# A change to a kernel

A Trainium2 kernel in raw Bass. Each change is traced through the code before it is run; then its result is given, and at the end why.

## The inputs

From the reference program:

~~~python
D_MODEL = 1024
BATCH = 1
SEQ = 512
DEPTH = 2
DEC_BATCH = 8
DEC_SEQ = 1
PAST_LEN = 2048
PAGE_SIZE = 128
N_MIXERS = 2
N_NSA_LAYERS = (DEPTH + 1) // 2
N_GLA_LAYERS = DEPTH // 2
NSA_HEADS = 16
NSA_HEAD_DIM = D_MODEL // NSA_HEADS
NSA_KV_HEADS = 4
NSA_GROUP = NSA_HEADS // NSA_KV_HEADS
NSA_Q_COLS = NSA_HEADS * NSA_HEAD_DIM
NSA_KV_COLS = 2 * NSA_KV_HEADS * NSA_HEAD_DIM
NSA_GATE_OFF = NSA_Q_COLS + 3 * NSA_KV_COLS
NSA_PROJ = NSA_GATE_OFF + 3 * NSA_HEADS
CMP_BLK = 64
SEL_BLK = 64
N_SEL = 16
WINDOW = 512
WIN_Q_BLK = 128
SEL_Q_BLK = 32
ATTN_SCALE = NSA_HEAD_DIM ** -0.5
ROPE_THETA = 10000.0
NEG_INF = -1e30
SEL_FORCE = 1e4
GLA_HEADS = 4
GLA_DK = D_MODEL // 2
GLA_DV = D_MODEL
GLA_DK_HEAD = GLA_DK // GLA_HEADS
GLA_DV_HEAD = GLA_DV // GLA_HEADS
GLA_RANK = 16
GLA_TAU = 16.0
GLA_CHUNK = 32
GLA_SCALE = GLA_DK_HEAD ** -0.5
GLA_PROJ = 2 * GLA_DK + 2 * GLA_DV + GLA_RANK
D_FF = -(-8 * D_MODEL // (3 * 256)) * 256
DN_ALPHA = (2.0 * DEPTH) ** 0.25
~~~

The reference program's inputs, by name, type and shape:

~~~text
x_prompt: float32 [1, 512, 1024]
x_sample: float32 [8, 1, 1024]
cache_cmp_kv: float32 [1, 160, 128, 2, 4, 64]
cache_slc_kv: float32 [1, 160, 128, 2, 4, 64]
cache_win_kv: float32 [1, 8, 512, 2, 4, 64]
state_gla: float32 [1, 8, 4, 128, 256]
page_table: int32 [8, 16]
nsa_w_in: float32 [1, 1024, 2608]
nsa_b_gate: float32 [1, 48]
nsa_pe_cmp: float32 [1, 64, 2, 64]
nsa_w_cmp1: float32 [1, 64, 2, 64, 64]
nsa_w_cmp2: float32 [1, 2, 64, 64]
nsa_w_out: float32 [1, 1024, 1024]
gla_w_in: float32 [1, 1024, 3088]
gla_w_gate2: float32 [1, 16, 512]
gla_b_gate2: float32 [1, 512]
gla_norm_g: float32 [1, 1024]
gla_w_out: float32 [1, 1024, 1024]
ffn_w_gu: float32 [2, 1024, 5632]
ffn_w_down: float32 [2, 2816, 1024]
ln_g: float32 [2, 2, 1024]
ln_b: float32 [2, 2, 1024]
~~~

## The kernel

This version passes the check below. Parts that the changes do not touch are left out, as marked.

~~~python
from collections import namedtuple
from contextlib import ExitStack
import numpy as np
import concourse.bass as bass
from concourse import mybir
ALU = mybir.AluOpType
ACT = mybir.ActivationFunctionType
AX = mybir.AxisListType
F32 = mybir.dt.float32
F32R = mybir.dt.float32r
I32 = mybir.dt.int32
BF16 = mybir.dt.bfloat16
# ... lines 13 to 16 left out
SEQ = 512
# ... lines 18 to 21 left out
ROWS = [P] * TILES + [NB]
# ... lines 23 to 26 left out
HEADS = 16
G = 4
R = 4
# ... lines 30 to 38 left out
DFF = 2816
FT = DFF // P
ALPHA = 4.0 ** 0.25
EPS = 1e-5
GH = 4
CH = 32
LOADS = 8
GLA_TAU = 16.0
VEC_B, VEC_N, VEC_Z = 32, 64, 72
VECS = VEC_Z + 4
GSCALE = 128 ** -0.5
SBUF_END = 229344
MOVE = 7
QB, SUBP, DEPTH, SP_B, VB_SP = 4, 2, 3, 3, 8
class Chain:
    def __init__(self, eng, sem):
        self.eng, self.sem, self.n = eng, sem, 0
    def step(self, ins):
        self.n += 1
        ins.then_inc(self.sem, 1)
        self.eng.wait_ge(self.sem, self.n)
class Semaphores:
    def __init__(self, nc):
        self.nc, self.all = nc, []
    def new(self, name):
        self.all.append(self.nc.alloc_semaphore(name))
        return self.all[-1]
    def recycle(self):
        self.nc.clear_and_free_semaphores(self.all)
        self.nc.all_engine_barrier()
        self.all = []
# ... lines 70 to 76 stand in the diff
def phase_project(nc, io, ps, xT, X, S, cst):
    RAWS, SLOTS = RAW, 3
    SPREAD0, FIRST = 5, 6
    NT = len(ROWS)
    QT = HEADS // 2
    BR = ("slc", "win", "cmp")
    W = io["nsa_w_in"][0].rearrange("(k p) n -> p k n", p=P)
    Wq = W[:, :, 0:HEADS * D].rearrange("p k (j a r d) -> p k j a r d", j=2, a=2, r=R)
    KV0 = {"cmp": 1024, "slc": 1536, "win": 2048}
    NU = QT + 4 * len(BR)
    ROPED = list(range(QT)) + [QT, QT + 1, QT + 4, QT + 5]
    NATURAL = {QT + 6: 0, QT + 10: 1}
    with ExitStack() as ctx:
        def sb(name, shape, dt=F32):
            return ctx.enter_context(nc.sbuf_tensor(name, shape, dt))
        def sem(name):
            return cst["sems"].new(name)
        raw = cst["raw"]
        high, low = sb("pw_high", [P, SLOTS, KT, P], F32R), sb("pw_low", [P, SLOTS, KT, P], F32R)
        kvT = sb("kvT", [P, 4, NTOK])
        rope = nc.alloc_sbuf_tensor_at("ropeT", [P, 4, NTOK], F32, offset=S["rows_at"])
        swap = sb("swap", [P, P])
        by_sin, by_cos = (nc.alloc_sbuf_tensor_at("by_" + n, [P, 2, NTOK], F32, offset=S["rows_at"] + (16 + 8 * i) * NTOK)
                          for i, n in enumerate(("sin", "cos")))
        LATE = -(-32 * NTOK // 1024)
        w1, pt = S["w1"], S["pt"]
        bg = sb("b_gate", [P, 48])
        gpre = sb("gpre", [P, NT, 48])
        slck, wink = sb("slck", [P, NT, 256]), sb("wink", [P, NT, 256])
        xn = nc.alloc_sbuf_tensor_at("xn", [P, NT, D_MODEL], F32, offset=S["naturals_at"])
        x_in = [sem("x_in%d" % t) for t in range(NT)]
# ... lines 108 to 130 left out
        def arrived(u):
# ... lines 132 to 138 left out
        def take_natural(copy, br, t, done):
            n = br * NT + t
            for a, dst in enumerate(natural(br)):
                ins = copy(dst[0:ROWS[t], t, :], ps[0:ROWS[t], 6 + n % 2, a * 256:a * 256 + 256])
            ins.then_inc(done, 1)
        def first_page(sp, m):
            page = sp.value_load(pt[0:1, m:m + 1], min_val=0, max_val=N_POOL - 1)
            sp.dma_start(S["rows0"][:, m].rearrange("p g d -> p (g d)"),
                         io["cache_cmp"][0].rearrange("n t a g d -> n t a (g d)")[bass.ds(page, 1), :, 0, :]
                         .rearrange("n t x -> (n t) x")).then_inc(cst["rows0_in"], 16)
        @block.sync
        def _(sp):
# ... lines 151 to 176 left out
            for br in range(3):
# ... lines 178 to 181 left out
                for a, src in enumerate(natural(br)):
# ... lines 183 to 189 left out
        def _(pool):
# ... lines 191 to 198 left out
            def x_low(n):
                t, hf = n // 2, n % 2
                pool.wait_ge(xh_done, n + 1)
                part = (slice(None), slice(4 * hf, 4 * hf + 4), slice(t * P, t * P + ROWS[t]))
                nc.gpsimd.tensor_tensor(X[1][part], xT[part], X[0][part].bitcast(F32), ALU.subtract).then_inc(xl_done, 1)
# ... lines 204 to 211 left out
            for u in range(NU):
                if u + SLOTS < NU:
                    take_low(u + SLOTS)
                if u in ROPED:
                    i = ROPED.index(u)
# ... lines 217 to 223 left out
        def _(pe):
# ... lines 225 to 260 left out
            for u in range(NU):
# ... lines 262 to 275 left out
                if u - 1 in ROPED:
                    swap_halves(ROPED.index(u - 1))
                if u in NATURAL:
                    turn(NATURAL[u])
            pe.wait_ge(w_in[NU % RAWS], arrived(NU))
# ... lines 281 to 287 left out
        @block.scalar
        def _(act):
            def round_high(u):
                if u >= SLOTS:
                    act.wait_ge(proj_done, u - SLOTS + 1)
                act.wait_ge(w_in[u % RAWS], arrived(u))
                nc.scalar.copy(high[:, u % SLOTS], raw[:, u % RAWS]).then_inc(high_done, 1)
            def naturals(br):
                for t in (1, 3):
                    act.wait_ge(nat_done, br * NT + t + 1)
                    take_natural(nc.scalar.copy, br, t, nat_act)
            for n in range(2 * NT):
                t, hf = n // 2, n % 2
                if n == FIRST:
                    round_high(0)
                act.wait_ge(xT_done, n + 1)
                part = (slice(None), slice(4 * hf, 4 * hf + 4), slice(t * P, t * P + ROWS[t]))
                nc.scalar.copy(X[0][part], xT[part]).then_inc(xh_done, 1)
            for u in range(1, SLOTS):
                round_high(u)
            for u in range(NU):
                if u in NATURAL:
                    naturals(NATURAL[u])
                act.wait_ge(proj_done, u + 1)
                b, f = (u - QT) // 4, (u - QT) % 4
                if b >= 1 and f < 2:
                    act.wait_ge(rope_done, QT + 2 * (b - 1) + f + 1)
                if b >= 1 and f >= 2:
                    act.wait_ge(nat_done, NT * b)
                nc.scalar.copy(halves(target(u)), ps[:, 2 * (u % 2):2 * (u % 2) + 2, 0:HALF]).then_inc(raw_done, 1)
                if u + SLOTS < NU:
# ... lines 319 to 328 stand in the diff
            nc.scalar.activation(S["gates"][:, 0:TILES, :], gpre[:, 0:TILES, :], ACT.Sigmoid).then_inc(gate_done, 1)
            nc.scalar.activation(S["gates"][0:NB, TILES, :], gpre[0:NB, TILES, :], ACT.Sigmoid).then_inc(gate_done, 1)
            naturals(2)
        @block.vector
        def _(dve):
            for n in range(2 * NT):
                t, hf = n // 2, n % 2
                dve.wait_ge(xtr_done, n + 1)
                src = ps[:, 4 + n % 4, :].rearrange("p (k t) -> p k t", k=4)[:, :, 0:ROWS[t]]
                nc.vector.tensor_copy(xT[:, hf * 4:hf * 4 + 4, t * P:t * P + ROWS[t]], src).then_inc(xT_done, 1)
            dve.wait_ge(tab_in, 48)
            def naturals(br):
                for t in (0, 2, 4):
                    dve.wait_ge(nat_done, br * NT + t + 1)
                    take_natural(nc.vector.tensor_copy, br, t, nat_dve)
            def rotate(i):
                dve.wait_ge(swap_done, i + 1)
                if i >= 2:
                    dve.wait_ge(rope_done, i - 1)
                nc.vector.tensor_tensor(halves(by_sin[:, i % 2]), ps[:, 4:6, 0:HALF], halves(rope[:, 1 if i < QT else 3]),
                                        ALU.mult).then_inc(sin_done, 1)
                dve.wait_ge(sin_done, i + 1)
                dve.wait_ge(cos_done, i + 1)
                nc.vector.tensor_tensor(roped(ROPED[i]), by_sin[:, i % 2], by_cos[:, i % 2], ALU.add).then_inc(rope_done, 1)
            for u in range(NU):
                if u - 1 in ROPED:
                    rotate(ROPED.index(u - 1))
                if u in NATURAL:
                    naturals(NATURAL[u])
            dve.wait_ge(gate_mm, 1)
            pg = ps[:, 0, 0:NT * 48].rearrange("p (t n) -> p t n", n=48)
            nc.vector.tensor_tensor(gpre[:, 0:TILES, :], pg[:, 0:TILES, :], bg[:].unsqueeze(1).to_broadcast([P, TILES, 48]),
                                    ALU.add).then_inc(gate_pre, 1)
            nc.vector.tensor_tensor(gpre[0:NB, TILES, :], pg[0:NB, TILES, :], bg[0:NB, :], ALU.add).then_inc(gate_pre, 1)
            naturals(2)
            dve.wait_ge(rope_done, len(ROPED))
            dve.wait_ge(raw_done, QT)
            dve.wait_ge(qz_zero, 1)
            for a in range(2):
                own = slice(64 * a, 64 * a + 64)
                q = S["qT"][own, :, SEQ:NTOK].rearrange("p (j r) b -> p j r b", j=2)
                for u in range(2):
                    dst = S["qs"][64 * u:64 * u + 64].rearrange("p b (j a r) -> p a j r b", j=2, a=2)[:, a]
                    for j in range(2):
                        nc.vector.tensor_copy(dst[:, j], q[:, j])
                for j in range(2):
                    h0 = 8 * j + 4 * a
                    nc.vector.tensor_copy(S["qz"][own, j, :, h0:h0 + 4].rearrange("p b r -> p r b"),
                                          S["qrT"][own, 4 * j:4 * j + 4, SEQ:NTOK])
            for br in range(2):
                nc.vector.tensor_copy(S["knew"][:, br], S["kT"][:, br, :, SEQ:NTOK])
def phase_compress(nc, io, ps, S, cst):
    QP, SHARE = ROW_UNIT, ROW_SHARE
    PARTS = NB * PAGES // QP
    EXTRA = TILES
    COLS = QP * G
    XC = EXTRA * G
    NALL = NB * PAGES * G + XC
# ... lines 387 to 394 stand in the diff
    def taken(n):
        return COLS + XC * (n in EX)
    with ExitStack() as ctx:
        def sb(name, shape, dt=F32):
            return ctx.enter_context(nc.sbuf_tensor(name, shape, dt))
        def sem(name):
            return cst["sems"].new(name)
        rows = (S["rows0"], sb("rows", [P, QP, G, D]))
        flat = [nc.alloc_sbuf_tensor_at("flat%d" % i, [P, 2, CD, WIDE], F32, offset=S["xT_at"] + 8 * CD * WIDE * i)
                for i in range(RING - 1)] + [sb("flat%d" % (RING - 1), [P, 2, CD, WIDE])]
        w1 = S["w1"]
        w2 = sb("w2", [P, D])
        hid = nc.alloc_sbuf_tensor_at("hid", [P, 2, NALL], F32, offset=cst["raw_at"])
        pe_bias = sb("pe_bias", [P, 2])
        pt = S["pt"]
        MAXC = COLS + XC
# ... lines 411 to 420 stand in the diff
        mx, sm = sb("mx_p", [P, NP4]), sb("sm_p", [P, NP4])
        sp_, vp = S["p_cmp"], S["vp"]
        vch = sem("p2_vchain")
        kp_zero, sT_done, sT_ready = sem("kp_zero"), sem("sT_done"), sem("sT_ready")
        ckx_ready, kp_ready, vp_done, vp_ready, s_done, s_taken, e_ready, e_done = (
            sem(n) for n in ("ckx_ready", "kp_ready", "vp_done", "vp_ready", "s_prompt", "s_taken", "shifted_prompt",
# ... lines 427 to 438 stand in the diff
            if n % 2 and n + 1 < len(UN):
                S["next_pages"][by] = row_pages(eng, S, (n + 1) // 2, by)
        def rows_there(eng, n):
# ... lines 442 to 453 stand in the diff
            if n in EX:
                for f in range(2):
                    src = S["cmpn"][:, 0:TILES, c * G * D:(c + 1) * G * D].rearrange("p t (g e) -> p e t g", g=G)
                    copy(dst[:, f, :, COLS:COLS + XC].rearrange("p e (t g) -> p e t g", g=G),
                         src[:, f * (D // 2) + CD * j:f * (D // 2) + CD * (j + 1)])
                copy(dst[:, :, :, PEC], S["pe_cmp"][:, c].rearrange("p (f e) -> p f e", f=2)[:, :, CD * j:CD * (j + 1)])
            src = rows[n % 2][:].rearrange("p s g (f e) -> p f e (s g)", f=2)
            copy(dst[:, :, :, 0:COLS], src[:, :, CD * j:CD * (j + 1), :]).then_inc(done, 1)
# ... lines 462 to 468 stand in the diff
                sp.dma_start(S[name][:], io[name + "_tab"]).then_inc(cst["att_tab"], 16)
# ... lines 470 to 477 stand in the diff
                c = UN[n][0]
                own = slice(64 * c, 64 * c + 64)
                act.wait_ge(pre_done, n + 1)
                if n >= 1:
# ... lines 482 to 505 stand in the diff
            sigmoid(len(UN) - 1)
        @block.vector
        def _(dve):
            ch = Chain(dve, vch)
            s4 = sp_[:].rearrange("p (t h) n -> p t h n", t=TILES)
            def new_keys():
                dve.wait_ge(ckx_done, 1)
                dve.wait_ge(kp_zero, 1)
                for c in range(2):
                    nc.vector.tensor_copy(S["ckT"][:, c, NALL - XC:NALL], ps[:, 6 + c, 0:XC]).then_inc(ckx_ready, 1)
                dve.wait_ge(ckx_ready, 2)
                for dup in range(2):
                    for hf in range(2):
                        src = S["ckT"][64 * hf:64 * hf + 64, 0, NALL - XC:NALL].rearrange("p (t j a) -> p a j t", j=2, a=2)[:, dup]
                        dst = kp[64 * dup:64 * dup + 64, :, 0:NPB].rearrange("p j (t u) -> p j t u", u=2)[:, :, :, hf]
                        nc.vector.tensor_copy(dst, src).then_inc(kp_ready, 1)
            def new_values():
                dve.wait_ge(vp_done, 1)
                nc.vector.tensor_copy(vp[:], ps[0:TILES * G, 7, P:2 * P]).then_inc(vp_ready, 1)
            def shift_scores():
                dve.wait_ge(pm_in, 16 * 2)
                dve.wait_ge(s_done, 1)
                for t in range(TILES):
                    src = ps[:, 4 + t, :].rearrange("p (h n) -> p h n", h=HEADS)[:, :, 0:NPB]
                    nc.vector.tensor_tensor(s4[:, t], src, S["pm_add"][:, t, :].unsqueeze(1).to_broadcast([P, HEADS, NPB]),
                                            ALU.add).then_inc(s_taken, 1)
                dve.wait_ge(s_taken, TILES)
                ch.step(nc.vector.tensor_reduce(mx[:], sp_[:], AX.X, ALU.max))
                nc.vector.tensor_tensor(sp_[:], sp_[:], mx[:].unsqueeze(2).to_broadcast([P, NP4, NPB]),
                                        ALU.subtract).then_inc(e_ready, 1)
# ... lines 536 to 547 left out
            def sides(n):
                c, p = UN[n]
                own, far = slice(64 * c, 64 * c + 64), slice(64 - 64 * c, 128 - 64 * c)
                bank = ps[:, 2 * (n % 2):2 * (n % 2) + 2, :]
                return own, far, bank
            def activate(n):
                c, p = UN[n]
                own, far, bank = sides(n)
                dve.wait_ge(chunk_done, CH * (n + 1))
                if n:
                    dve.wait_ge(pre_done, n)
                if p == 0:
                    nc.vector.tensor_copy(pe_bias[own, 1:2], bank[far, 0, PEC:PEC + 1]).then_inc(bias_done, 1)
                    dve.wait_ge(bias_done, 2 * c + 1)
                    nc.vector.tensor_tensor(pe_bias[own, 0:1], bank[own, 0, PEC:PEC + 1], pe_bias[own, 1:2],
                                            ALU.add).then_inc(bias_done, 1)
                nc.vector.tensor_copy(other[own, :, 0:taken(n)], bank[far, :, 0:taken(n)]).then_inc(other_done, 1)
                dve.wait_ge(other_done, n + 1)
                dve.wait_ge(bias_done, 2 * c + 2)
                if n:
                    dve.wait_ge(hid_done, n)
                nc.vector.scalar_tensor_tensor(out=pre[own, :, 0:taken(n)], in0=bank[own, :, 0:taken(n)], scalar=pe_bias[own, 0:1],
                                               in1=other[own, :, 0:taken(n)], op0=ALU.add, op1=ALU.add).then_inc(pre_done, 1)
            def finish(n):
                c, p = UN[n]
                own, far, bank = sides(n)
                dve.wait_ge(sig_done, n + 1)
                dve.wait_ge(pre_done, n + 1)
                if n in EX:
                    nc.vector.tensor_tensor(hid[own, :, NALL - XC:NALL], pre[own, :, COLS:COLS + XC], sig[own, :, COLS:COLS + XC],
                                            ALU.mult)
                nc.vector.tensor_tensor(hid[own, :, p * COLS:(p + 1) * COLS], pre[own, :, 0:COLS],
# ... lines 580 to 586 stand in the diff
                    if j == 3 and n:
                        finish(n - 1)
                    if j == 3 and n == 4:
                        new_values()
                if n == 3:
                    new_keys()
                if n == 5:
                    shift_scores()
                if n == 6:
                    prompt_softmax()
            activate(len(UN) - 1)
            finish(len(UN) - 1)
            for c in range(2):
                dve.wait_ge(ck_done, 1)
                nc.vector.tensor_copy(S["ckT"][:, c, 0:NALL - XC], ps[:, 4 + c, 0:NALL - XC])
        @block.tensor
        def _(pe):
            def new_blocks():
                pe.wait_ge(w2_in, 32)
                pe.wait_ge(hid_done, len(EX))
                for hf in range(2):
                    for c in range(2):
                        half = slice(64 * c, 64 * c + 64)
                        ins = nc.tensor.matmul(ps[64 * hf:64 * hf + 64, 6 + c, 0:XC], w2[half, :], hid[half, hf, NALL - XC:NALL],
                                               start=True, stop=True, tile_position=(64 * c, 64 * hf))
                ins.then_inc(ckx_done, 1)
            def prompt_values():
                pe.wait_ge(ckx_ready, 2)
                nc.tensor.transpose(ps[0:TILES * G, 7, P:2 * P], S["ckT"][:, 1, NALL - XC:NALL],
                                    cst["ident"][:]).then_inc(vp_done, 1)
            def prompt_scores():
                pe.wait_ge(kp_ready, 4)
                pe.wait_ge(vp_ready, 1)
                for j in range(2):
                    for r in range(R):
                        for u in range(2):
                            a = slice(64 * u, 64 * u + 64)
                            ins = nc.tensor.matmul(ps[32 * r:32 * r + 32, 4 + 2 * j + u, :], kp[a, j, :],
                                                   S["qT"][a, R * j + r, 0:SEQ], start=True, stop=True,
                                                   tile_position=(64 * u, 32 * r))
                    ins.then_inc(sT_done, 1)
            def turn_scores():
                pe.wait_ge(sT_ready, G)
                for t in range(TILES):
                    for g in range(G):
                        ins = nc.tensor.transpose(ps[:, 4 + t, g * P:(g + 1) * P], sT[:, g, t * P:(t + 1) * P], cst["ident"][:])
                ins.then_inc(s_done, 1)
            beside = {(3, 4): new_blocks, (4, 0): prompt_values, (4, 6): prompt_scores, (5, 2): turn_scores}
            for n, (c, p) in enumerate(UN):
                m = PEC + 1 if n in EX else COLS
                if p == 0:
                    pe.wait_ge(cst["w1_in"][c], 32)
                if n >= 2:
                    pe.wait_ge(pre_done, n - 1)
                for j in range(CH):
# ... lines 642 to 648 stand in the diff
                                half = slice(64 * hf, 64 * hf + 64)
                                ins = nc.tensor.matmul(ps[64 * far:64 * far + 64, 2 * (n % 2) + hf, 0:m],
                                                       w1[half, c, CD * j + e + D // 2 * far, :], flat[k % RING][half, far, e, 0:m],
                                                       start=(j == 0 and e == 0), stop=(j == CH - 1 and e == CD - 1),
                                                       tile_position=(64 * hf, 64 * far))
                    ins.then_inc(chunk_done, 1)
            pe.wait_ge(hid_done, len(UN))
            pe.wait_ge(s_taken, TILES)
            for hf in range(2):
                for c in range(2):
                    half = slice(64 * c, 64 * c + 64)
                    ins = nc.tensor.matmul(ps[64 * hf:64 * hf + 64, 4 + c, 0:NALL - XC], w2[half, :], hid[half, hf, 0:NALL - XC],
                                           start=True, stop=True, tile_position=(64 * c, 64 * hf))
            ins.then_inc(ck_done, 1)
def load_pages(eng, io, S, i, step, batches, arrived, free=None):
    kind, q, s = step
    a, slot = 0 if kind == "k" else 1, i % DEPTH
    pt, ring = S["pt"], S["ring"]
    pages = []
    if s < PAGES // SUBP:
        at = [(q * QB + b) * PAGES + s * SUBP + m for b in batches for m in range(SUBP)]
        pages = [eng.value_load(pt[0:1, x:x + 1], min_val=0, max_val=N_POOL - 1) for x in at]
    if free is not None:
        free(eng)
    cache = io["cache_slc"][0].rearrange("n t a g d -> n t a (g d)")
    wcache = io["cache_win"][0].rearrange("b (w p) a g d -> b p w a (g d)", p=P)
    for n, b in enumerate(batches):
        if s < PAGES // SUBP:
            for m in range(SUBP):
                eng.dma_start(ring[:, slot, b, m, :],
                              cache[bass.ds(pages[n * SUBP + m], 1), :, a, :].rearrange("n t x -> (n t) x"))\
                    .then_inc(arrived[slot], 16)
        else:
            w = (s - PAGES // SUBP) * SUBP
            eng.dma_start(ring[:, slot, b], wcache[q * QB + b, :, w:w + SUBP, a, :]).then_inc(arrived[slot], 32)
def diagonal_v(eng, S, heads, arrived):
    npb = SEQ // BLK
    for h in heads:
        for u in range(2):
            eng.dma_start(S["vb"][h * npb + u:(h + 1) * npb:2, h, :],
                          S["vp"][h // R:TILES * G:G, u * D:(u + 1) * D]).then_inc(arrived, 16)
def phase_cmp_attention(nc, io, ps, S, cst):
    NPB = SEQ // BLK
    COLS = NB * PAGES * G
    with ExitStack() as ctx:
        def sb(name, shape, dt=F32):
            return ctx.enter_context(nc.sbuf_tensor(name, shape, dt))
        def sem(name):
            return cst["sems"].new(name)
# ... lines 698 to 813 left out
def phase_attention(nc, io, ps, X, S, cst, next_units):
    assert SEQ // BLK <= N_SEL and SEQ <= WIN
    UN = [(p, t, br) for p in range(HEADS // 2) for t in (3, 0, 2, 1) for br in range(2)]
    U = len(UN)
# ... lines 818 to 829 left out
    TLAG, VLAG, EB = 4, 5, 4
    def width(n):
        return (UN[n][1] + 1) * P
    def blocks(n):
        k = UN[n][1] + 1
# ... lines 835 to 837 left out
    for n in range(U + VLAG + 1):
        prompt.append(("qk", n, 0, 2.2 * width(n) / 1000 if n < U else 0.0))
        if TLAG <= n < U + TLAG:
            for f, part in enumerate(blocks(n - TLAG)):
                prompt.append(("turn", n - TLAG, f, 0.11 * len(part)))
# ... lines 843 to 873 left out
    for step in dealt:
# ... lines 875 to 878 left out
        if step[0] == "pv":
            pair_open = UN[step[1]][2] == 0
# ... lines 881 to 883 left out
    FILL = {step: f for f, step in enumerate(x for x in ORDER if x[0] in ("turn", "keys", "probs", "back"))}
    LAST_SCORES = max(at for at, x in enumerate(ORDER) if x[0] == "scores")
    SWITCH = next(at for at, x in enumerate(ORDER) if at > LAST_SCORES and x[0] == "pv" and UN[x[1]][2] == 0)
    NEAR = {x[1] for at, x in enumerate(ORDER) if at < SWITCH and x[0] == "pv"}
# ... lines 888 to 890 left out
    SCORES_TO = {x: sum(y[0] == "scores" for y in ORDER[0:at]) for at, x in enumerate(ORDER) if x[0] == "pv"}
    PAIRS_TO = {x: sum(y[0] == "pv" and UN[y[1]][2] == 1 for y in ORDER[0:at])
                for at, x in enumerate(ORDER) if x[0] == "scores"}
    WHOLE_AT = {}
    for at, x in enumerate(ORDER):
        if x[0] == "pv" and UN[x[1]][2] == 1:
            WHOLE_AT[next(y for y in ORDER[at:] if y[0] in ("qk", "scores"))] = x[1]
    def by_act(step):
        kind, n, f = step
        if kind == "turn":
            return f == 0 and UN[n][1] != 1
# ... lines 902 to 904 left out
    with ExitStack() as ctx:
        def sb(name, shape, dt=F32):
            return ctx.enter_context(nc.sbuf_tensor(name, shape, dt))
        def sem(name):
            return cst["sems"].new(name)
# ... lines 910 to 923 left out
        pTs = [nc.alloc_sbuf_tensor_at("pTs%d" % q, [P, NPG, P], F32, offset=S[at])
               for q, at in enumerate(("qT_at", "naturals_at"))]
# ... lines 926 to 955 left out
        def load(eng, i, batches, arrived):
# ... lines 957 to 961 left out
            load_pages(eng, io, S, i, STEPS[i], batches, arrived, free)
# ... lines 963 to 973 left out
        def _(pool):
            def scale(n):
                w = width(n)
                pool.wait_ge(rg_ready, n + 1)
                part = e[n % EB][:, :, 0:w]
                nc.gpsimd.tensor_tensor(part, part, rg[:, n % 4].unsqueeze(2).to_broadcast([P, 2, w]), ALU.mult)\
# ... lines 980 to 986 left out
        def _(pe):
# ... lines 988 to 992 left out
            def qk(n):
                p, t, br = UN[n]
# ... lines 995 to 1005 left out
            def turn(n, f):
                pe.wait_ge(scaled, n + 1)
                b = fill(("turn", n, f))
                for x, (a, k) in enumerate(blocks(n)[f]):
# ... lines 1010 to 1012 left out
            def pv(n):
                p, t, br = UN[n]
# ... lines 1015 to 1140 left out
        def take(eng, copy, step):
# ... lines 1142 to 1144 left out
            if kind == "turn":
                if n >= 2:
                    eng.wait_ge(ppv_done, n - 1)
                part = blocks(n)[f]
                x = sum(len(b) for b in blocks(n)[0:f])
                ins = copy(pT[:, n % 2, x:x + len(part), :].rearrange("p k n -> p (k n)"), src[:, 0:len(part) * P])
# ... lines 1151 to 1161 left out
        def _(act):
# ... lines 1163 to 1172 left out
            def out_high(n):
                p, t, _ = UN[n]
# ... lines 1175 to 1181 left out
            for step in ORDER:
# ... lines 1183 to 1185 left out
                if kind == "qk" and n > VLAG and UN[n - VLAG - 1][2] == 1:
# ... lines 1187 to 1194 left out
        def _(dve):
# ... lines 1196 to 1203 left out
            def gate(n):
                p, t, br = UN[n]
# ... lines 1206 to 1215 left out
            def out_low(n):
                p, t, _ = UN[n]
                dve.wait_ge(o_high, n // 2 + 1)
                part = (slice(None), p, slice(t * P, (t + 1) * P))
                dve.wait_ge(o_done, n // 2 + 1)
                nc.vector.scalar_tensor_tensor(out=X[1][part], in0=o_raw[:, n // 2 % 2], scalar=1.0,
                                               in1=X[0][part].bitcast(F32), op0=ALU.mult, op1=ALU.subtract)
# ... lines 1223 to 1264 left out
            def take_back(q):
                step = ("back", q, 0)
                dve.wait_ge(fill_done, FILL[step] + 1)
                for low in range(2):
                    for a in range(2):
                        src = ps[own(a), bank(step), 0:P].rearrange("p (b x) -> p b x", x=32)[:, :, 0:HEADS]
                        src = src.rearrange("p b (j a r) -> p a j r b", j=2, a=2)[:, a]
                        for j in range(2):
                            part = (own(a), slice(R * j, R * j + R), slice(SEQ + q * QB, SEQ + (q + 1) * QB))
                            if low:
                                ins = nc.vector.tensor_tensor(X[1][part], src[:, j], X[0][part].bitcast(F32), ALU.subtract)
                            else:
                                ins = nc.vector.tensor_copy(X[0][part], src[:, j])
# ... lines 1278 to 1291 left out
            for step in ORDER:
# ... lines 1293 to 1299 left out
                if kind == "qk" and n > VLAG and UN[n - VLAG - 1][2] == 1:
# ... lines 1301 to 1316 left out
LAST_ROWS = tuple((t * P, t * P + n) for t, n in enumerate(ROWS))
LAST_ORDER = (0, 1, 3, 2, 4)
RANK = {t: n for n, t in enumerate(LAST_ORDER)}
RAW, RING, AHEAD, BEGUN, LOADED = 4, 8, 2, 4, 6
# ... lines 1321 to 1329 left out
class Walk:
    def __init__(self, stages, bounds, begun):
        self.units, self.passes, self.norms, self.first = [], [], [], []
        for s, (units, head, tail) in enumerate(stages):
# ... lines 1334 to 1347 left out
        self.end = {p: i for i, p in enumerate(self.passes)}
# ... lines 1349 to 1351 left out
        self.others = [i - g for i, g in enumerate(self.gates)]
        self.ups = [kinds[:i].count("up") for i in range(self.n + 1)]
    def cast_at(self, i):
        if i < 0:
            return range(min(RING, len(self.units)))
        u, hf = self.passes[i]
        return [u + RING] if hf == 1 and u + RING < len(self.units) else []
    def hidden_at(self, u, k, hf):
        stage = max(s for s, at in enumerate(self.first) if at <= u)
        return self.ups[self.end[(self.first[stage - 1] + 2 * k + 1, hf)]] + 1
    def norm_at(self, i, after):
        return [n for n, (_, _, e) in enumerate(self.norms) if min(e + after, self.n - 1) == i]
# ... lines 1364 to 1368 left out
def paired(t):
    return isinstance(t.W, tuple)
# ... lines 1371 to 1378 left out
def phase_trunk(nc, io, ps, cst, name, xT, X, H, stages, bounds, store, early=0, cast=0, begun=0, moved=None, then=None):
# ... lines 1380 to 1386 left out
    TURN = -NU % RING if then is not None else 0
    hidden_read = max(i for i, (u, _) in enumerate(passes) if units[u].src == "h")
    src = {"x": X, "h": H}
    bank0 = BANK0 if begun else 0
    with ExitStack() as ctx:
        def sb(n, shape, dt=F32):
            return ctx.enter_context(nc.sbuf_tensor(n + "_" + name, shape, dt))
        def sem(n):
            return cst["sems"].new(n + "_" + name)
        raw, w_in = cst["raw"], cst["w_in"][name]
        own = sb("w_own", [P, RING - AHEAD, 2, KT, P], F32R)
# ... lines 1398 to 1413 left out
        def arrived(u):
            return sum(64 if paired(units[v]) else 16 for v in range(u % RAW, u + 1, RAW))
        def high(u):
            s = (u + TURN) % RING
            return cst["w_high"][:, s] if s < AHEAD else (kept if s < BEGUN else own)[:, s - AHEAD, 0]
        def low(u):
            s = (u + TURN) % RING
# ... lines 1421 to 1426 left out
        def last_in(s):
            return max(u for u in range(NU) if (u + TURN) % RING == s)
# ... lines 1429 to 1460 left out
        def _(sp):
# ... lines 1462 to 1464 left out
            for u, t in enumerate(units):
# ... lines 1466 to 1510 left out
        def _(pe):
# ... lines 1512 to 1537 left out
            def turned_part(t, some):
                for k in some:
# ... lines 1540 to 1558 left out
            for n, (_, hf, e) in enumerate(norms):
# ... lines 1560 to 1563 left out
            for i, (u, hf) in enumerate(passes):
                t = units[u]
                for n, (_, _, e) in enumerate(norms):
# ... lines 1567 to 1597 left out
            for n, (_, _, e) in enumerate(norms):
# ... lines 1599 to 1605 left out
        def _(act):
            def round_high(u):
                k = units[u].kc
                if u >= RING:
                    made(act, walk.end[(u - RING, 1)])
                act.wait_ge(w_in[u % RAW], arrived(u))
# ... lines 1612 to 1694 left out
        def _(dve):
# ... lines 1696 to 1737 left out
            for i, (u, hf) in enumerate(passes):
# ... lines 1739 to 1797 left out
                for n in norm_at(i, 2):
                    w = width(norms[n][1])
                    dve.wait_ge(squared, 2 * n + 2)
                    for q, half in enumerate((4, 2, 1)):
# ... lines 1802 to 1824 left out
def phase_gla(nc, io, ps, xT, X, T, cst, r_units, next_units):
    NT = len(ROWS)
    NCH = SEQ // CH
    CPT = P // CH
# ... lines 1829 to 1834 left out
    BY_DVE = (1, 2, 3)
# ... lines 1836 to 1841 left out
    for b in range(NB):
# ... lines 1843 to 1848 left out
        if b in (0, 1, 3, 4, 6):
            ORDER.append(("pass", 8 + (0, 1, 3, 4, 6).index(b)))
# ... lines 1851 to 1886 left out
    with ExitStack() as ctx:
        def sb(name, shape, dt=F32):
            return ctx.enter_context(nc.sbuf_tensor("g_" + name, shape, dt))
        def sem(name):
            return cst["sems"].new("g_" + name)
# ... lines 1892 to 1954 left out
        def taken(eng, step, f=0):
            at, n = BANK[FILL[step] + f]
            eng.wait_ge(fill_out[at], n + 1)
        def evicted(eng, i):
            if i in BY_DVE:
                eng.wait_ge(r_dve, BY_DVE.index(i) + 1)
            else:
                eng.wait_ge(r_act, i + 1 - sum(j < i for j in BY_DVE))
# ... lines 1963 to 1967 left out
        def filled(eng, step, f=0):
# ... lines 1969 to 1976 left out
        def arrived(u):
# ... lines 1978 to 2046 left out
        def _(pe):
# ... lines 2048 to 2066 left out
            def low_rank():
                pe.wait_ge(cst["tabs_in"], 16)
                for f, c in enumerate((slice(0, SEQ), slice(SEQ, NTOK))):
# ... lines 2070 to 2126 left out
            def update(u):
# ... lines 2128 to 2134 left out
                for c in range(CPT):
                    if u:
                        pe.wait_ge(st_done, 8 * (u - 1) + 2 * (c + 1))
                    rr = slice(c * CH, (c + 1) * CH)
                    for s in range(2):
                        h = 2 * hp + s
                        ins = nc.tensor.matmul(ps[:, 2 + c, s * 256:(s + 1) * 256], ksn[rr, t, h, :],
                                               v[rr, t, h * 256:(h + 1) * 256], start=True, stop=True,
                                               tile_position=(c * CH, 0))
                    ins.then_inc(kv_done, 1)
            def output(t):
                taken(pe, ("att", t))
                pe.wait_ge(st_done, 8 * (2 * t + 2))
                for hp in range(2):
                    at = fill(("o", t), hp)
                    for s in range(2):
# ... lines 2151 to 2153 left out
                        for c in range(CPT):
                            j = t * CPT + c
                            if j:
                                ins = nc.tensor.matmul(ps[c * CH:(c + 1) * CH, at, dv], q[:, h, j * CH:(j + 1) * CH],
                                                       st[:, (j - 1) % SLOTS, h, :], start=False, stop=True,
                                                       tile_position=(0, c * CH), skip_group_check=True)
# ... lines 2160 to 2217 left out
        def _(act):
            ch = Chain(act, ach)
            def round_high(u):
                act.wait_ge(mm_done, 2 * (u - AHEAD) + 2)
                act.wait_ge(w_in[u % RAW], arrived(u))
                nc.scalar.copy(high[:, u % AHEAD], raw[:, u % RAW]).then_inc(high_done, 1)
            for step in ORDER:
                kind, n = step
                if kind == "pass":
                    u, hf = PASSES[n]
                    if n not in BY_DVE:
# ... lines 2229 to 2292 left out
                elif kind == "silu":
                    evicted(act, NP - 1)
                    evicted(act, BY_DVE[-1])
# ... lines 2296 to 2319 left out
        def _(dve):
# ... lines 2321 to 2339 left out
            for step in ORDER:
                kind, n = step
                if kind == "low":
                    for f, c in enumerate((slice(0, SEQ), slice(SEQ, NTOK))):
# ... lines 2344 to 2358 left out
                elif kind == "pass" and n in BY_DVE:
# ... lines 2360 to 2374 left out
                elif kind == "decay":
                    dve.wait_ge(lb_ready, 1)
                    l4 = lb[:].rearrange("p h (c n) -> p h c n", n=CH)
                    d4 = ks.rearrange("p h (c n) -> p h c n", n=CH)
                    nc.vector.tensor_tensor(d4, l4[:, :, :, CH - 1:CH].to_broadcast([P, GH, NCH, CH]), l4,
                                            ALU.subtract).then_inc(d_ready, 1)
                elif kind == "scale_q":
# ... lines 2382 to 2384 left out
                    nc.vector.tensor_copy(ends[:], ep[:].rearrange("p h (c n) -> p h c n", n=CH)[:, :, :, CH - 1])\
# ... lines 2386 to 2453 left out
def shape_tables():
# ... lines 2455 to 2472 left out
    return {"ropeT_tab": np.ascontiguousarray(rope), "swap_tab": swap.astype(f), "ident_tab": np.eye(P, dtype=f), "pm_01_tab": ok.astype(f),
# ... lines 2474 to 2476 left out
            "gla_mask_tab": ((q // CH == q.T // CH) & (q <= q.T)).astype(np.int32),
            "gla_reset_tab": np.broadcast_to(f(1) * (np.arange(SEQ) % CH != 0), (P, SEQ)).astype(f),
# ... lines 2479 to 2491 left out
def build(nc, io):
    with ExitStack() as top:
        def sb(name, shape, dt=F32):
            return top.enter_context(nc.sbuf_tensor(name, shape, dt))
        ps = top.enter_context(nc.psum_tensor("ps", [P, 8, 512], F32))
        cst = {"ident": sb("ident", [P, P]), "in": top.enter_context(nc.semaphore("consts_in")), "n": 16,
               "window_out": top.enter_context(nc.semaphore("window_out"))}
        cst["ps"] = ps
        for part in ("sp", "sw"):
            cst["pages_" + part] = [top.enter_context(nc.semaphore("pages_%s%d" % (part, i))) for i in range(DEPTH)]
        cst["w1_in"] = [top.enter_context(nc.semaphore("w1_in%d" % c)) for c in range(2)]
        for n in ("rows0_in", "cmp_out", "cmp_tab", "att_tab", "vb_in_sp", "vb_in_sw"):
# ... lines 2504 to 2509 left out
        S = {"next_pages": {}}
# ... lines 2511 to 2514 left out
        with nc.Block() as block, nc.sbuf_tensor("vec_rows", [VECS, P], F32) as rows, \
                nc.semaphore("vec_in") as vec_in, nc.semaphore("vec_tr") as vec_tr:
# ... lines 2517 to 2538 left out
        cst["pre_high"], cst["pre_low"] = ({n: top.enter_context(nc.semaphore("pre_%s_%s" % (part, n))) for n in ("g", "t1")}
                                           for part in ("high", "low"))
# ... lines 2541 to 2545 left out
        X = [x_parts[:, part] for part in range(2)] + [x_parts]
        Wo = io["nsa_w_out"][0].rearrange("(j a r d) n -> a d j r n", j=2, a=2, r=R)
        out_units = linear_units((Wo[0], Wo[1]), KT, "x", "res")
        with ExitStack() as nsa:
# ... lines 2550 to 2563 left out
            S["rows_at"] = SBUF_END - ROW_UNIT * G * D * 4
            S["rows0"] = nc.alloc_sbuf_tensor_at("rows0", [P, ROW_UNIT, G, D], F32, offset=S["rows_at"])
            S["w1"] = nc.alloc_sbuf_tensor_at("w1", [P, 2, D, D], F32, offset=S["x_at"])
            S["pe_cmp"] = nc.alloc_sbuf_tensor_at("pe_cmp", [P, 2, D], F32, offset=S["x_at"] + 8 * D * D)
# ... lines 2568 to 2570 left out
            S["pt"] = nsa.enter_context(nc.sbuf_tensor("pt", [1, NB * PAGES], I32))
# ... lines 2572 to 2602 left out
        H = [h_parts[:, part] for part in range(2)] + [h_parts]
# ... lines 2604 to 2616 left out
        kept = [tuple(io[n][0, b].rearrange("t a g d -> (t a g d)")[at * G * D * 2:(at + WIN - 1) * G * D * 2]
# ... lines 2618 to 2632 left out
def kernel(**inputs):
# ... lines 2634 to 2636 left out
    arrays, io = {}, {}
# ... lines 2638 to 2641 left out
        io[name] = nc.dram_tensor("in_" + name, a.shape, mybir.dt.from_np(a.dtype), kind="ExternalInput").ap()
    for name, shape in _OUTS:
        io[name] = nc.dram_tensor("out_" + name, shape, F32, kind="ExternalOutput").ap()
    build(nc, io)
    r = _run(nc, [arrays], core_ids=[0])
    return tuple(r.results[0]["out_" + name] for name, _ in _OUTS)
~~~

## The check

Each version is built for the chip and then run in the instruction-level simulator with its race detector on. The run must end, and the outputs must be finite and agree with the reference within bounds. A version can fail by a data race, a semaphore race, a deadlock, NaN or inf, wrong values, a read of memory that it has not written, or a refusal by the build. The simulator fills memory that was never written with NaN and refuses most reads of bytes that still belong to an earlier tile.

## Change 1, to the kernel above

~~~diff
--- before.py
+++ after.py
@@ -70,7 +70,7 @@
 def split_heads(x, a):
     return 8 * (x // R) + 4 * a + x % R
 ROW_UNIT = 32
-ROW_SHARE = (0, 14, 20, ROW_UNIT)
+ROW_SHARE = (0, 14, 27, ROW_UNIT)
 def row_pages(eng, S, p, by):
     return [eng.value_load(S["pt"][0:1, p * ROW_UNIT + m:p * ROW_UNIT + m + 1], min_val=0, max_val=N_POOL - 1)
             for m in range(ROW_SHARE[by], ROW_SHARE[by + 1])]
@@ -319,10 +319,10 @@
                     round_high(u + SLOTS)
             for c in range(2):
                 for hf in range(2):
-                    act.dma_start(w1[64 * hf:64 * hf + 64, c], io["nsa_w_cmp1"][0, :, c]).then_inc(cst["w1_in"][c], 16)
+                    act.dma_start(S["pe_cmp"][64 * hf:64 * hf + 64, c], io["nsa_pe_cmp"][0, :, c, :]).then_inc(cst["rows0_in"], 16)
             for c in range(2):
                 for hf in range(2):
-                    act.dma_start(S["pe_cmp"][64 * hf:64 * hf + 64, c], io["nsa_pe_cmp"][0, :, c, :]).then_inc(cst["rows0_in"], 16)
+                    act.dma_start(w1[64 * hf:64 * hf + 64, c], io["nsa_w_cmp1"][0, :, c]).then_inc(cst["w1_in"][c], 16)
             act.wait_ge(pt_in, 16)
             S["next_pages"][1] = row_pages(act, S, 0, 1)
             act.wait_ge(gate_pre, 2)
@@ -387,8 +387,10 @@
     UN = [(c, p) for p in range(PARTS) for c in range(2)]
     EX = (0, 1)
     PEC = COLS + XC
-    CD, RING = 4, 4
+    CD, RING, LEFT = 4, 4, 2
     CH = D // 2 // CD
+    BY_POOL = (2, 6)
+    BY_DVE = tuple(j for j in range(CH) if j not in BY_POOL)
     WIDE = -(-(PEC + 1) // 4) * 4
     NP4 = TILES * HEADS
     NPB = SEQ // BLK
@@ -411,10 +413,11 @@
         other, pre, sig = (nc.alloc_sbuf_tensor_at("c_" + n, [P, 2, MAXC], F32,
                                                    offset=cst["raw_at"] + 8 * NALL + 8 * MAXC * i)
                            for i, n in enumerate(("other", "pre", "sig")))
-        rows_sp, rows_act, rows_sw = ([sem("rows_%s%d" % (n, s)) for s in range(2)] for n in ("sp", "act", "sw"))
+        most_rows, rest_of_rows = ([[sem("%s_rows_%s%d" % (some, n, s)) for s in range(2)] for n in ("sp", "act", "sw")]
+                                   for some in ("most", "rest_of"))
         w2_in, pm_in = sem("w2_in"), sem("pm_in")
-        flat_act, flat_dve, chunk_done, other_done, pre_done, sig_done, hid_done = (
-            sem(n) for n in ("flat_act", "flat_dve", "chunk_done", "other_done", "pre_done", "sig_done", "hid_done"))
+        flat_pool, flat_dve, chunk_done, other_done, pre_done, sig_done, hid_done = (
+            sem(n) for n in ("flat_pool", "flat_dve", "chunk_done", "other_done", "pre_done", "sig_done", "hid_done"))
         bias_done, ck_done, ckx_done = sem("bias_done"), sem("ck_done"), sem("ckx_done")
         kp = sb("kp", [P, 2, 32])
         sT = nc.alloc_sbuf_tensor_at("sT", [P, G, SEQ], F32, offset=S["naturals_at"])
@@ -427,12 +430,15 @@
                              "exp_prompt"))
         block = ctx.enter_context(nc.Block())
         cache = io["cache_cmp"][0].rearrange("n t a g d -> n t a (g d)")
-        def load_part(eng, n, by, arrived):
+        def load_part(eng, n, by):
             if n >= 2:
-                eng.wait_ge(flat_act, CH // 2 * (n - 1))
-                eng.wait_ge(flat_dve, CH // 2 * (n - 1))
+                eng.wait_ge(flat_pool, len(BY_POOL) * (n - 1))
+                eng.wait_ge(flat_dve, len(BY_DVE) * (n - 1))
+                for part, there in enumerate(most_rows):
+                    eng.wait_ge(there[(n - 1) % 2], 16 * (SHARE[part + 1] - SHARE[part] - LEFT) * (n // 2))
             for m, page in zip(range(SHARE[by], SHARE[by + 1]), S["next_pages"][by]):
                 c = UN[n][0]
+                arrived = (most_rows if m < SHARE[by + 1] - LEFT else rest_of_rows)[by]
                 eng.dma_start(rows[n % 2][:, m].rearrange("p g d -> p (g d)"),
                               cache[bass.ds(page, 1), :, c, :].rearrange("n t x -> (n t) x"))\
                     .then_inc(arrived[n % 2], 16)
@@ -442,12 +448,13 @@
             if n == 0:
                 eng.wait_ge(cst["rows0_in"], 16 * (QP + 4))
                 return
-            for by, arrived in enumerate((rows_sp, rows_act, rows_sw)):
-                eng.wait_ge(arrived[n % 2], 16 * (SHARE[by + 1] - SHARE[by]) * (n // 2 + n % 2))
+            for by in range(3):
+                eng.wait_ge(most_rows[by][n % 2], 16 * (SHARE[by + 1] - SHARE[by] - LEFT) * (n // 2 + n % 2))
+                eng.wait_ge(rest_of_rows[by][n % 2], 16 * LEFT * (n // 2 + n % 2))
         def flatten(eng, copy, n, j, done):
             c, k = UN[n][0], CH * n + j
             dst = flat[k % RING]
-            if j < 2:
+            if j in (BY_POOL[0], BY_DVE[0]):
                 rows_there(eng, n)
             if k >= RING:
                 eng.wait_ge(chunk_done, k - RING + 1)
@@ -462,7 +469,7 @@
         @block.sync
         def _(sp):
             for n in range(1, len(UN)):
-                load_part(sp, n, 0, rows_sp)
+                load_part(sp, n, 0)
             for name in ("mask_s", "gsum", "expand", "tri"):
                 sp.dma_start(S[name][:], io[name + "_tab"]).then_inc(cst["cmp_tab"], 16)
             for name in ("gmask", "hot", "hmask"):
@@ -470,8 +477,13 @@
             sp.wait_ge(cst["cmp_out"], 16 * 4)
         @block.gpsimd
         def _(pool):
-            for n in range(1, len(UN)):
-                load_part(pool, n, 2, rows_sw)
+            for n in range(len(UN)):
+                for j in BY_POOL:
+                    flatten(pool, nc.gpsimd.tensor_copy, n, j, flat_pool)
+                if n == 0:
+                    load_part(pool, 1, 2)
+                if n + 2 < len(UN):
+                    load_part(pool, n + 2, 2)
         @block.scalar
         def _(act):
             def sigmoid(n):
@@ -482,24 +494,23 @@
                     act.wait_ge(hid_done, n)
                 nc.scalar.activation(sig[own, :, 0:taken(n)], pre[own, :, 0:taken(n)], ACT.Sigmoid).then_inc(sig_done, 1)
             for n in range(len(UN)):
-                for j in range(0, CH, 2):
-                    flatten(act, nc.scalar.copy, n, j, flat_act)
-                    if j == 2 and n:
-                        sigmoid(n - 1)
+                if n:
+                    sigmoid(n - 1)
                 if n == 6:
                     act.wait_ge(e_ready, 1)
                     nc.scalar.activation(sp_[:], sp_[:], ACT.Exp, scale=SCALE).then_inc(e_done, 1)
                 if n == 0:
-                    load_part(act, 1, 1, rows_act)
+                    load_part(act, 1, 1)
                     for c in range(2):
                         act.dma_start(w2[64 * c:64 * c + 64], io["nsa_w_cmp2"][0, c]).then_inc(w2_in, 16)
                     for name in ("pm_add", "pm_01"):
                         act.dma_start(S[name][:], io[name + "_tab"]).then_inc(pm_in, 16)
                 if n + 2 < len(UN):
-                    load_part(act, n + 2, 1, rows_act)
+                    load_part(act, n + 2, 1)
                 if n == 4:
                     act.wait_ge(cst["cmp_out"], 16 * 4)
-                    act.wait_ge(flat_dve, CH // 2 * len(EX))
+                    act.wait_ge(flat_dve, len(BY_DVE) * len(EX))
+                    act.wait_ge(flat_pool, len(BY_POOL) * len(EX))
                     for g in range(G):
                         act.wait_ge(sT_done, g // 2 + 1)
                         nc.scalar.copy(sT[:, g], ps[:, 4 + g, :]).then_inc(sT_ready, 1)
@@ -580,7 +591,7 @@
                                         sig[own, :, 0:COLS], ALU.mult).then_inc(hid_done, 1)
             nc.vector.memset(kp[:], 0.0).then_inc(kp_zero, 1)
             for n in range(len(UN)):
-                for j in range(1, CH, 2):
+                for j in BY_DVE:
                     flatten(dve, nc.vector.tensor_copy, n, j, flat_dve)
                     if j == 1 and n:
                         activate(n - 1)
@@ -642,7 +653,10 @@
                     k = CH * n + j
                     if (n, j) in beside:
                         beside[n, j]()
-                    pe.wait_ge(flat_dve if j % 2 else flat_act, k // 2 + 1)
+                    if j in BY_POOL:
+                        pe.wait_ge(flat_pool, len(BY_POOL) * n + BY_POOL.index(j) + 1)
+                    else:
+                        pe.wait_ge(flat_dve, len(BY_DVE) * n + BY_DVE.index(j) + 1)
                     for e in range(CD):
                         for far in range(2):
                             for hf in range(2):
~~~

### Trace

1. Hunks in order.
 - `ROW_SHARE` becomes (0, 14, 27, 32): 14 pages on sync, 13 on scalar, 5 on gpsimd.
 - In the projection phase the scalar queue issues `pe_cmp` before `w1` (semaphores `rows0_in`, `w1_in`).
 - `LEFT = 2`, `BY_POOL = (2, 6)`, `BY_DVE = (0, 1, 3, 4, 5, 7)`.
 - Row semaphores split into `most_rows` and `rest_of_rows`; `flat_act` becomes `flat_pool`.
 - `load_part` gains waits on the previous unit's most rows; `rows_there` and `flatten` follow.
 - gpsimd flattens and then loads; scalar stops flattening; the `sT` guard, the vector loop and the tensor waits are renumbered.

2. Constants. D = 64, so `CH = 64//2//4 = 8`; `QP` = 32, 128 pages, `PARTS` = 4, 8 units. `COLS` = 128, `XC` = 16, `PEC` = 144, `WIDE` = 148. `BY_DVE` has 6 entries and contains 1 and 3, so `if j == 1 and n: activate(n - 1)` and both `j == 3` branches still run.

3. The DMA swap. Does `pe_cmp` now land over live X data? Both transfers stood back to back on one queue after the same waits (the loop ends with `proj_done` = NU), with nothing between them. Whatever wait protects one protects the other. Totals stay 4×16 on `rows0_in` and 32 per `w1_in[c]`. Closed.

4. Shares. Most counts are 12, 11 and 3, rest 2 each, summing to 32. `next_pages[1]` comes from `row_pages(act, S, 0, 1)`, 13 values, and `zip` covers m = 14..26. Later calls use the same shares. The first gpsimd and sync page lists are set in left-out lines. Scalar holds 13 page registers; sync already holds 14.

5. Row reads. Can `rows_there` pass early? Slot 1 receives units 1, 3, 5, 7, slot 0 units 2, 4, 6. `n // 2 + n % 2` gives 1, 1, 2, 2, 3, 3, 4 for n = 1..7, the exact number of units in that slot. Each wait asks for everything issued so far, so no partial mix of transfers reaches it, which is the danger the Trainium skill's DMA page names for transfers sharing a semaphore. Unit n+2 adds to the slot only after `flat_pool` ≥ 2(n+1) and `flat_dve` ≥ 6(n+1), and both flatteners have passed `rows_there(n)` by then. Vector waits at j = 0 and gpsimd at j = 2, each at its first chunk. This holds.

6. The new wait in `load_part`. For n = 2: slot 1, factor 1, so 192, 176 and 48, exactly unit 1's most. For n = 3: slot 0, factor 1, unit 2. For n = 7: slot 0, factor 3, units 2, 4, 6. Can another queue add unit n+1 to the waited parity early? An engine issuing unit 3 into slot 1 first needs unit 2's most rows from all three queues, so each of them already passed its slot-1 wait. No semaphore race. The untested rest rows are in different semaphores and are waited on by `rows_there`.

7. Row overwrites. Unit 2 writes `rows0` after `flat_pool` ≥ 2 and `flat_dve` ≥ 6, that is all 8 chunks of unit 0. Unit 7 waits 12 and 36, units 0..5. Scalar no longer reads rows. Closed.

8. The ring. Chunk k uses slot k%4: gpsimd j = 2, 6 always means slot 2, vector uses 0, 1, 3. Before writing, k waits `chunk_done` ≥ k−3. For k = 6 that is 3, covering chunk 2. For k = 34 (unit 4, j = 2) it is 31, covering chunk 30. For k = 62 it is 59. Tensor waits: k = 2 needs `flat_pool` 1, k = 6 needs 2, k = 34 needs 9; k = 7 needs `flat_dve` 6, k = 8 needs 7. They match the increments one for one.

9. Legality on gpsimd. `flatten` reads `rows`, `cmpn` and `pe_cmp` and writes `flat`, with at most three free dims; (s g) merges with a uniform step of 64. `rows`, `flat` and `pe_cmp` are SBUF, since they are so allocated; `cmpn` is allocated in left-out lines and is taken to be SBUF too. No cross-partition read occurs, so the skill's warning about consecutive Pool instructions on different cores is not triggered. Only the last copy increments. Does that cover the four before it? Each core takes its instructions in order, and the skill's GPSIMD page says completion needs all eight cores, so the last completion covers the earlier writes. Columns 128..144 are thus written before tensor reads `m` = 145 in units 0 and 1.

10. Deadlock at the start. Scalar issues load 1 at once; gpsimd flattens j = 2 then j = 6 (`chunk_done` ≥ 3, needing vector chunks 0, 1 and pool 2), then load 1. Load 2 on each queue waits for unit 1's most and unit 0's flattening; neither needs unit 2. Vector needs unit 1 rows only at chunk 8. Tensor needs `w1_in`, issued earlier. No cycle.

11. A middle trip, n = 4. Scalar: `sigmoid(3)` needs `pre_done` 4 from `activate(3)` after vector's (4, 1), which needs rows 4, loaded at scalar iteration 2. Load 6 then waits for unit 4's flattening; vector's `finish(3)` has its `sig_done`. Unit 5's most rows were issued by gpsimd after unit 3. Then `sT_done`: tensor (4, 6) needs `vp_ready`, given by vector at (4, 3). Scalar's `sT_ready` frees tensor at (5, 2). Scalar n = 5: `sigmoid(4)` needs `activate(4)` with `chunk_done` 40, reached before (5, 2). n = 6: `sigmoid(5)` then `e_ready`, set after vector's unit 5. Last: `sigmoid(7)` follows the loop, matching `activate(7)`, `finish(7)`.

12. `sT` over the naturals. Its last readers are unit 0 and 1 flattens; scalar waits `flat_dve` ≥ 12 and `flat_pool` ≥ 4, plus `cmp_out` 64. Closed.

13. Waits removed with scalar's flattening. `w2`, `pm_add`, `pm_01` and load 1 now issue without scalar first seeing `rows0_in` and `chunk_done` 3. Those ordered only rows0, `pe_cmp`, w1 and flat slots, all live tensors distinct from these targets by name; the placement of `pm_add` is in left-out lines. Rows slot 1 was already written at once by the other two queues. `sigmoid` keeps its own `pre_done` and `hid_done` waits.

14. Weighing. Nothing found breaks order, counts or progress. The riskiest new access is unit n's row load against gpsimd's read of the same slot, closed by `eng.wait_ge(flat_pool, len(BY_POOL) * (n - 1))`. The remaining doubt lies in left-out page setup and the detector's view of gpsimd's unsignalled copies. The forecast is a pass.

Verdict before the run: it passes the check (chance of passing: 86 in 100).

### Result

The version passed the check. It also gave the right result on a Trainium2 chip.

## Why change 1 passed

A near version failed with a semaphore race:

~~~text
SemaphoreRace: Pool (I-3610) waits for semaphore $170 rows_sp1 >= 192, which can be met by SP (I-2586) (incremented it to 16), SP (I-2593) (incremented it to 32), SP (I-2600) (incremented it to 48), SP (I-2607) (incremented it to 64), SP (I-2614) (incremented it to 80), SP (I-2621) (incremented it to 96), SP (I-2628) (incremented it to 112), SP (I-2635) (incremented it to 128), SP (I-2642) (incremented it to 144), SP (I-2649) (incremented it to 160), SP (I-2656) (incremented it to 176), SP (I-2663) (incremented it to 192) and also by SP (I-2600) (incremented it to 48), SP (I-2607) (incremented it to 64), SP (I-2614) (incremented it to 80), SP (I-2621) (incremented it to 96), SP (I-2628) (inc [cut]
~~~

From that version to this one (the hunks that bear on the fault; 4 others are left out):

~~~diff
--- before.py
+++ after.py
@@ -388,5 +388,5 @@
     EX = (0, 1)
     PEC = COLS + XC
-    CD, RING = 4, 4
+    CD, RING, LEFT = 4, 4, 2
     CH = D // 2 // CD
     BY_POOL = (2, 6)
@@ -414,5 +414,6 @@
                                                    offset=cst["raw_at"] + 8 * NALL + 8 * MAXC * i)
                            for i, n in enumerate(("other", "pre", "sig")))
-        rows_sp, rows_act, rows_sw = ([sem("rows_%s%d" % (n, s)) for s in range(2)] for n in ("sp", "act", "sw"))
+        most_rows, rest_of_rows = ([[sem("%s_rows_%s%d" % (some, n, s)) for s in range(2)] for n in ("sp", "act", "sw")]
+                                   for some in ("most", "rest_of"))
         w2_in, pm_in = sem("w2_in"), sem("pm_in")
         flat_pool, flat_dve, chunk_done, other_done, pre_done, sig_done, hid_done = (
@@ -430,12 +431,13 @@
         block = ctx.enter_context(nc.Block())
         cache = io["cache_cmp"][0].rearrange("n t a g d -> n t a (g d)")
-        def load_part(eng, n, by, arrived):
+        def load_part(eng, n, by):
             if n >= 2:
                 eng.wait_ge(flat_pool, len(BY_POOL) * (n - 1))
                 eng.wait_ge(flat_dve, len(BY_DVE) * (n - 1))
-                for part, there in enumerate((rows_sp, rows_act, rows_sw)):
-                    eng.wait_ge(there[(n - 1) % 2], 16 * ((SHARE[part + 1] - SHARE[part]) * (n // 2) - 2))
+                for part, there in enumerate(most_rows):
+                    eng.wait_ge(there[(n - 1) % 2], 16 * (SHARE[part + 1] - SHARE[part] - LEFT) * (n // 2))
             for m, page in zip(range(SHARE[by], SHARE[by + 1]), S["next_pages"][by]):
                 c = UN[n][0]
+                arrived = (most_rows if m < SHARE[by + 1] - LEFT else rest_of_rows)[by]
                 eng.dma_start(rows[n % 2][:, m].rearrange("p g d -> p (g d)"),
                               cache[bass.ds(page, 1), :, c, :].rearrange("n t x -> (n t) x"))\
@@ -447,6 +449,7 @@
                 eng.wait_ge(cst["rows0_in"], 16 * (QP + 4))
                 return
-            for by, arrived in enumerate((rows_sp, rows_act, rows_sw)):
-                eng.wait_ge(arrived[n % 2], 16 * (SHARE[by + 1] - SHARE[by]) * (n // 2 + n % 2))
+            for by in range(3):
+                eng.wait_ge(most_rows[by][n % 2], 16 * (SHARE[by + 1] - SHARE[by] - LEFT) * (n // 2 + n % 2))
+                eng.wait_ge(rest_of_rows[by][n % 2], 16 * LEFT * (n // 2 + n % 2))
         def flatten(eng, copy, n, j, done):
             c, k = UN[n][0], CH * n + j
~~~

The place most likely to break is the new wait in `load_part`, which asks for only part of a unit's rows before the next unit's loads are issued. It holds because that part has its own semaphores. `arrived = (most_rows if m < SHARE[by + 1] - LEFT else rest_of_rows)[by]` sends sync's first 12 pages to one semaphore and its last 2 to another. The wait for unit 2 is then 16·12·1 = 192, the full total issued there. Unit 3's loads, the next increments on it, need unit 2's most rows from all three queues, so every queue has already passed its slot-1 wait.

The near version put all 14 pages on `rows_sp1` and waited for 16·(14·1 − 2) = 192 of 224. The message says that Pool (I-3610) can be met by SP I-2586 to I-2663, or by a set beginning at I-2600, so without the first two. The deciding rule, from the message, is that different increments must not be able to meet one wait. The Trainium skill's DMA page gives the reason: completion is not FIFO per issuing engine. The reads were gated separately by the full total in `rows_there`, so wrong data on a chip from that wait is unlikely (not run).

The trace in hindsight. The forecast was right. Steps 5 and 6 decided it: "exactly unit 1's most" with 192, 176 and 48, and the argument that unit 3 cannot increment early. Step 14 names the row overwrite as riskiest, though the partial-count wait was the tighter place.

Step 9 is false in "the four before it": in units 0 and 1 two `cmpn` copies and one `pe_cmp` copy precede the signalled one, so three. Its conclusion stands.

Step 9 on `cmpn` being SBUF, step 13 on `pm_add` and step 4 on the first page lists rest on left-out lines. The pass settles for the checker the doubts about page setup and the unsignalled gpsimd copies, and the chip gave the right result in its run.

To carry over. When a change makes a wait ask for fewer DMA completions than have been issued on a semaphore, check whether another subset could reach the count. Splitting the awaited group onto its own semaphore closes this if each wait equals that group's full total and the next group's increments are ordered after the wait or after the increments that the wait counted.
